# A change to a kernel

A Trainium2 kernel in raw Bass for eight cores. Each change is traced through the code before it is run; then its result is given, and at the end why.

## The inputs

From the reference program:

~~~python
D_MODEL = 1024
BATCH = 8
SEQ = 2048
DEPTH = 4
CHUNK = 64
Q_BLOCK = 128
EPS = 1e-6
NEG_INF = -1e30
FOX_HEADS = 8
FOX_HEAD_DIM = 64
FOX_WIDTH = FOX_HEADS * FOX_HEAD_DIM
CONV_WIDTH = D_MODEL - FOX_WIDTH
CONV_TAPS = 3
FOX_GATE_BIAS_MEAN = 2.0
AB_IN_COLS = 3 * FOX_WIDTH + FOX_HEADS + 3 * CONV_WIDTH
HGRN_HEADS = 8
HGRN_HEAD_DIM = D_MODEL // HGRN_HEADS
HGRN_WIDTH = HGRN_HEADS * HGRN_HEAD_DIM
C_IN_COLS = 4 * HGRN_WIDTH
FFN_HIDDEN = -(-8 * D_MODEL // (3 * 256)) * 256
N_AB_LAYERS = (DEPTH + 1) // 2
N_C_LAYERS = DEPTH // 2
kernel_name = "hybrid_fox_shortconv_hgrn2_trunk"
def setup_inputs(seed: int = 0) -> dict:
    key = jax.random.key(seed)
    ks = jax.random.split(key, 14)
    f32 = jnp.float32
    def w(k, shape, fan_in):
        return jax.random.normal(k, shape, f32) * (fan_in ** -0.5)
    def gain(k, shape):
        return 1.0 + 0.02 * jax.random.normal(k, shape, f32)
    return {
        "x": jax.random.normal(ks[0], (BATCH, SEQ, D_MODEL), f32),
        "norm_mix": gain(ks[1], (DEPTH, D_MODEL)),
        "norm_ffn": gain(ks[2], (DEPTH, D_MODEL)),
        "final_norm": gain(ks[3], (D_MODEL,)),
        "ab_w_in": w(ks[4], (N_AB_LAYERS, D_MODEL, AB_IN_COLS), D_MODEL),
        "fox_f_bias": FOX_GATE_BIAS_MEAN + 0.5 * jax.random.normal(ks[5], (N_AB_LAYERS, FOX_HEADS), f32),
        "conv_w": w(ks[6], (N_AB_LAYERS, CONV_TAPS, CONV_WIDTH), CONV_TAPS),
        "ab_w_out": w(ks[7], (N_AB_LAYERS, D_MODEL, D_MODEL), D_MODEL),
        "c_w_in": w(ks[8], (N_C_LAYERS, D_MODEL, C_IN_COLS), D_MODEL),
        "c_lower_bounds": 0.5 * jax.random.normal(ks[9], (N_C_LAYERS, HGRN_WIDTH), f32),
        "c_head_norm": gain(ks[10], (N_C_LAYERS, HGRN_WIDTH)),
        "c_w_out": w(ks[11], (N_C_LAYERS, HGRN_WIDTH, D_MODEL), HGRN_WIDTH),
        "ffn_w_in": w(ks[12], (DEPTH, D_MODEL, 2 * FFN_HIDDEN), D_MODEL),
        "ffn_w_out": w(ks[13], (DEPTH, FFN_HIDDEN, D_MODEL), FFN_HIDDEN),
    }
~~~

## The kernel

This version passes the check below. Parts that the changes do not touch are left out, as marked.

~~~python
import contextlib
import numpy as np
import concourse.bass as bass
import concourse.mybir as mybir
from concourse.bass_utils import run_bass_kernel_spmd
F32 = mybir.dt.float32
BF16 = mybir.dt.bfloat16
AF = mybir.ActivationFunctionType
ALU = mybir.AluOpType
S = 2048
D = 1024
NKC = 8
# ... lines 13 to 19 left out
NUNITS = 22
# ... lines 21 to 24 left out
C_GFIN = 64
C_CONVW = 72
C_CLB = 96
C_HNORM = 112
C_FBIAS = 128
NSMALL = 136
# ... lines 31 to 33 left out
DV_NFB = 48
NDERIV = 56
K_IDENT = 0
K_ONES = 128
K_MASKNEG = 256
# ... lines 39 to 42 left out
    def __init__(self, nc, es, name):
        self.sem = es.enter_context(nc.semaphore(name))
        self.cnt = 0
        self.name = name
class Eng(SemObj):
    def __init__(self, nc, es, name, h, skip_self=False):
        super().__init__(nc, es, "s_" + name)
        self.h = h
        self.waited = {}
        self.skip_self = skip_self
class Res:
    __slots__ = ("name", "writers", "readers")
    def __init__(self, name):
        self.name = name
        self.writers = {}
        self.readers = {}
class Buf:
    def __init__(self, ap, res):
        self.ap = ap
        self.res = list(res)
class Tracker:
    def __init__(self):
        self.plan = False
    @staticmethod
    def _merge(deps, d):
        for so, v in d.items():
            if deps.get(so, 0) < v:
                deps[so] = v
    def _wait(self, eng, reads, writes):
# ... lines 72 to 77 left out
        for so, v in deps.items():
            if so is eng and eng.skip_self:
                continue
            if eng.waited.get(so, 0) >= v:
                continue
            eng.h.wait_ge(so.sem, v)
            eng.waited[so] = v
    def op(self, eng, fn, reads=(), writes=()):
# ... lines 86 to 88 left out
        inst = fn()
# ... lines 90 to 95 left out
    def dma(self, q, so, fn, reads=(), writes=()):
# ... lines 97 to 99 left out
        inst = fn()
        so.cnt += 16
        inst.then_inc(so.sem, 16)
# ... lines 103 to 108 left out
    for it in items:
# ... lines 110 to 117 left out
def build(layers, final, n_ab, n_c, n_ffn, comps=("mix", "ffn")):
    nc = bass.Bass("TRN2", target_bir_lowering=False)
    es = contextlib.ExitStack()
    T = Tracker()
    def dram(name, shape, kind="ExternalInput"):
        return nc.dram_tensor(name, list(shape), F32, kind=kind).ap()
    xT_d = dram("xT", [D, S])
# ... lines 125 to 131 stand in the diff
    ab_out_d = dram("ab_out", [max(n_ab, 1), 4, 128, 8 * 256])
    c_q_d = dram("c_q", [max(n_c, 1), 8, 128, NKC * 128])
    c_f_d = dram("c_f", [max(n_c, 1), 8, 128, NKC * 128])
    c_g_d = dram("c_g", [max(n_c, 1), 8, 128, NKC * 128])
# ... lines 136 to 139 left out
    chl_d = nc.dram_tensor("chl_scr", [8, 3, S], BF16, kind="Internal").ap()
    with es:
        def sb(name, shape, dt):
            return es.enter_context(nc.sbuf_tensor(name, list(shape), dt))
        xT = sb("xT_sb", [128, NKC, S], F32)
        hT = sb("hT_sb", [128, NKC, S], BF16)
        ring = sb("ring", [128, RING_BYTES // 2], BF16)
        U = sb("U", [128, NUNITS, S], BF16)
        small = sb("small_sb", [128, NSMALL], F32)
        deriv = sb("deriv_sb", [128, NDERIV], F32)
# ... lines 150 to 152 left out
        ps = es.enter_context(nc.psum_tensor("ps", [128, 8, 512], F32))
        psf = ps[:, :, :].rearrange("p b c -> p (b c)")
        PE = Eng(nc, es, "pe", nc.tensor, skip_self=True)
        ACT = Eng(nc, es, "act", nc.scalar)
        DVE = Eng(nc, es, "dve", nc.vector)
        POOL = Eng(nc, es, "pool", nc.gpsimd)
        SP = Eng(nc, es, "sp", nc.sync)
        ring_sems = [SemObj(nc, es, f"ring{i}") for i in range(RING_SEMS)]
        ring_sem_res = [Res(f"ringsem{i}") for i in range(RING_SEMS)]
        sem_xc = [SemObj(nc, es, f"xload{c}") for c in range(8)]
        sem_wo = [SemObj(nc, es, f"wout{c}") for c in range(4)]
# ... lines 164 to 166 left out
        sem_rows = [SemObj(nc, es, f"rows{i}") for i in range(8)]
        sem_chlw = SemObj(nc, es, "chlw")
        x_res = [[Res(f"x{c}_{t}") for t in range(4)] for c in range(NKC)]
        h_res = [[Res(f"h{c}_{t}") for t in range(4)] for c in range(NKC)]
        ht_res = [[h_res[c][t] for c in range(NKC)] for t in range(4)]
        Uf = U[:, :, :].rearrange("p a b -> p (a b)")
        u_res = [Res(f"u{i}") for i in range(NUNITS * 4096 // GRAN)]
        bank = [Res(f"bank{i}") for i in range(8)]
        ring_res = [Res(f"ring{i}") for i in range(RING_BYTES // GRAN)]
        small_res = Res("small")
        deriv_res = Res("deriv")
        cst_res = Res("cst")
# ... lines 179 to 184 stand in the diff
            if dt == F32:
                ap = ap.bitcast(F32)
            if shape is not None:
                ap = ap.rearrange(shape[0], **shape[1])
            return Buf(ap, u_res[off // GRAN:(off + nbytes - 1) // GRAN + 1])
        def ubuf(u0, n, dt=BF16, parts=128, shape=None):
            return abuf(u0 * 4096, n * 4096, dt, parts, shape)
        ident = cst[:, K_IDENT:K_IDENT + 128]
        onesb = cst[:, K_ONES:K_ONES + 128]
        maskneg = cst[:, K_MASKNEG:K_MASKNEG + 128]
        cmask = cst[:, K_CMASK:K_CMASK + 128]
        scanmask = cst[:, K_SCAN:K_SCAN + 1024]
        def v4(ap):
            return ap.rearrange("p (a b) -> p a b", a=4)
        class WStream:
            def __init__(self):
                self.plan = []
                self.i_issue = 0
                self.i_get = 0
                self.live = []
                self.head = 0
                self.slots = {}
# ... lines 207 to 220 left out
            def _pump(self):
                while self.i_issue < len(self.plan):
# ... lines 223 to 236 left out
                    T.dma(POOL, ring_sems[k], lambda: nc.gpsimd.dma_start(out=dst, in_=src),
# ... lines 238 to 262 left out
        W = WStream()
        def proj_fm(w, c0, m, banks):
            for kc in range(NKC):
                def fn():
                    inst = None
                    for tt in range(4):
                        inst = nc.tensor.matmul(ps[0:m, banks[tt], :], lhsT=w.ap[:, kc, c0:c0 + m],
                                                rhs=hT[:, kc, tt * 512:(tt + 1) * 512],
                                                start=(kc == 0), stop=(kc == NKC - 1))
                    return inst
                T.op(PE, fn, reads=flat_res(w, h_res[kc]), writes=[bank[b] for b in banks])
        def proj_tile(w, c0, m, b, t):
            def fn():
                inst = None
                for kc in range(NKC):
                    inst = nc.tensor.matmul(ps[0:m, b, :], lhsT=w.ap[:, kc, c0:c0 + m],
                                            rhs=hT[:, kc, t * 512:(t + 1) * 512],
                                            start=(kc == 0), stop=(kc == NKC - 1))
                return inst
            T.op(PE, fn, reads=flat_res(w, ht_res[t]), writes=[bank[b]])
        class Norm:
            def __init__(self, gcol, ssbanks, u0):
                self.sq = [abuf(u0 * 4096 + i * 1024, 1024) for i in range(4)]
                self.rs = [abuf(u0 * 4096 + 4096 + i * 2048, 2048, F32) for i in range(2)]
                self.gcol = gcol
                self.ssbanks = ssbanks
                self.todo = []
# ... lines 290 to 311 left out
            def apply(self, n=NKC):
                while self.todo and n:
# ... lines 314 to 318 left out
                    dst = xT if fin else hT
# ... lines 320 to 325 left out
            def store(self, t, c=0, n=NKC):
                sl = slice(t * 512, (t + 1) * 512)
                T.dma(SP, sem_out, lambda: nc.sync.dma_start(
                    out=yT_d[c * 128:(c + n) * 128, sl].rearrange("(a p) s -> p a s", p=128), in_=xT[:, c:c + n, sl]),
                    reads=[x_res[k][t] for k in range(c, c + n)])
        class Ready:
            def __init__(self):
                self.left = []
            def need(self, t):
                while self.left and self.left[0][0] <= t:
                    self.left.pop(0)[1]()
            def hint(self):
# ... lines 338 to 344 stand in the diff
                    nm.ss(t, c)
                nm.apply()
            rd = Ready()
# ... lines 348 to 356 stand in the diff
                self.nb = 0
            def step(self, banks):
                t, dc, ja, jb = self.order.pop(0)
                last = jb == self.nk
                b = banks[self.nb % len(banks)]
                self.nb += 1
                w = self.w(dc // 2)
# ... lines 364 to 374 stand in the diff
                sl = slice(t * 512, (t + 1) * 512)
                T.op(DVE, lambda: nc.vector.tensor_tensor(out=xT[:, dc, sl], in0=xT[:, dc, sl], in1=ps[:, b, :], op=ALU.add),
                     reads=[bank[b], x_res[dc][t]], writes=[x_res[dc][t]])
                if last:
# ... lines 379 to 383 left out
            def run(self, banks):
                while self.order:
                    self.step(banks)
                rd = Ready()
# ... lines 388 to 394 left out
        def load_wout(units, src, first=0):
            out = []
            for dcp in range(first, first + len(units)):
# ... lines 398 to 400 left out
                T.dma(POOL, sem_wo[dcp], lambda: nc.gpsimd.dma_start(out=dst.ap, in_=s_), writes=dst.res)
                out.append(bf)
            return out
        def ffn(gl, fi, rd, gnext):
# ... lines 405 to 408 left out
            for hc in range(NHC):
# ... lines 410 to 440 left out
                if hc == n0 - 1:
                    for dcp in range(4):
                        wo = W.get(("ffn_out", gl, dcp), ffn_out_d[fi, dcp][:, 0:n0 * 256], n0, 256)
                        for dcl in range(2):
                            dc = dcp * 2 + dcl
                            b0 = 4 * dcl
                            for j in range(n0):
                                a = ubuf(j, 1)
                                def fn():
# ... lines 450 to 456 left out
                            T.op(DVE, lambda: nc.vector.tensor_tensor(out=v4(xT[:, dc, :]), in0=v4(xT[:, dc, :]),
                                                                      in1=ps[:, b0:b0 + 4, :], op=ALU.add),
                                 reads=flat_res(bank[b0:b0 + 4], x_res[dc]), writes=x_res[dc])
                        W.release(wo)
            op = OutProj(w2, NHC - n0, act, gnext, [6, 7], 20)
# ... lines 462 to 678 stand in the diff
            VO0, AB0, BB0, CB0 = 0, 32 * KB, 40 * KB, 48 * KB
            QT0, KT0, G0 = 56 * KB, 61 * KB, 65 * KB
            KD0, O20, DM0, W0, SB0 = 72 * KB, 73 * KB, 74 * KB, 76 * KB, 78 * KB
            RS0, OG0, KE0 = 80 * KB, 82 * KB, 86 * KB
# ... lines 683 to 685 left out
            AB, BB, CB = [abuf(o, 8 * KB, F32) for o in (AB0, BB0, CB0)]
            CB3 = CB.ap.rearrange("p (c t) -> p c t", t=128)
            QT = lambda h, q: quarter(QT0, (4 * h + q) % 5)
            G = lambda h, q: quarter(G0, (4 * h + q) % 7)
            KT = lambda q: quarter(KT0, q)
            VO = lambda h, q: quarter(VO0 + h * 4096, q)
# ... lines 692 to 695 left out
            pend = []
# ... lines 697 to 707 left out
            def flush():
                while pend:
                    e, eb = pend.pop(0)
                    e(eb)
# ... lines 712 to 729 left out
                def evac(b, q):
                    dst = quarter(AB0, q, 1, F32)
                    T.op(ACT, lambda: nc.scalar.activation(out=dst.ap, in_=ps[:, b, :], func=AF.Sigmoid),
                         reads=[bank[b]], writes=dst.res)
                return proj_items("c_f", c_f_d[ci, h], h, evac)
            def g_items(h):
                def evac(b, q):
                    dst = G(h, q)
                    T.op(ACT, lambda: nc.scalar.activation(out=dst.ap, in_=ps[:, b, :], func=AF.Silu),
                         reads=[bank[b]], writes=dst.res)
# ... lines 740 to 742 left out
                def evac(b, q):
                    dst = QT(h, q)
                    e = quarter(BB0, q, 1, F32)
                    T.op(DVE, lambda: nc.vector.scalar_tensor_tensor(out=dst.ap, in0=ps[:, b, :], scalar=noml,
                                                                     in1=e.ap, op0=ALU.mult, op1=ALU.mult),
                         reads=flat_res(bank[b], e, deriv_res), writes=dst.res)
# ... lines 749 to 769 left out
                    def evac(b, t2=t2):
                        o = Uf[:, 2 * pair * 2048:(2 * pair + 2) * 2048].rearrange("p (a x) -> p a x", a=2)[
                            :, :, t2 * 256:(t2 + 1) * 256]
                        res = [r for a in range(2) for r in abuf((2 * pair + a) * 4096 + t2 * 512, 512).res]
                        T.op(ACT, lambda: nc.scalar.copy(out=o, in_=ps[:, b, :].rearrange("p (a x) -> p a x", a=2)),
                             reads=[bank[b]], writes=res)
# ... lines 776 to 863 left out
                def fn():
                    inst = None
                    for i in range(n):
                        inst = nc.tensor.matmul(ps[:, 6, i * 128:(i + 1) * 128], lhsT=kd.ap[:, i * 128:(i + 1) * 128],
                                                rhs=v.ap[:, i * 128:(i + 1) * 128], start=True, stop=True)
                    return inst
# ... lines 870 to 1012 left out
        one_ap = deriv[:, NDERIV - 2:NDERIV - 1]
        def setup():
            T.dma(SP, sem_misc, lambda: nc.sync.dma_start(out=small[:, :], in_=small_d[:, :]), writes=[small_res])
            T.dma(POOL, sem_cst, lambda: nc.gpsimd.dma_start(out=cst[:, :], in_=const_d[:, :]), writes=[cst_res])
            for t in range(4):
                for k in range(2):
                    T.dma(SP, sem_xc[2 * t + k], lambda: nc.sync.dma_start(
# ... lines 1020 to 1054 left out
        T.plan = True
        body()
        T.plan = False
# ... lines 1058 to 1069 left out
    tt = np.arange(1024)[None, :]
    c[:, K_SCAN:K_SCAN + 1024] = np.broadcast_to((tt % 128) != 64, (128, 1024))
    return c
def _pack_small(inp):
    sm = np.zeros((128, NSMALL), np.float32)
# ... lines 1075 to 1079 left out
        for tap in range(3):
# ... lines 1081 to 1085 left out
def _ktile(w, cols):
    n, k, m = w.shape
    t = w.reshape(n, k // 128, 128, m // cols, cols).transpose(0, 3, 2, 1, 4)
    return np.ascontiguousarray(t.reshape(n, m // cols, 128, (k // 128) * cols))
def _prep_weights(inp):
# ... lines 1091 to 1104 stand in the diff
        "c_v": _ktile(cw[:, :, 2048:3072], 256), "c_g": _ktile(cw[:, :, 3072:4096], 128),
        "c_out": _ktile(inp["c_w_out"], 256),
        "ffn_in": _ktile(fin, 256), "ffn_out": _ktile(inp["ffn_w_out"], 256),
    }
_NC_CACHE = {}
def run_layers(xT_list, inp, wts, layer_ids, final, comps=("mix", "ffn")):
    n_ab = sum(1 for l in layer_ids if l % 2 == 0)
# ... lines 1112 to 1120 left out
    key = (tuple(layer_ids), final, tuple(comps))
    if key not in _NC_CACHE:
        _NC_CACHE[key] = build(layers, final, n_ab, n_c, n_f, comps)
    nc = _NC_CACHE[key]
    ab_ids = [l // 2 for l in layer_ids if l % 2 == 0] or [0]
    c_ids = [l // 2 for l in layer_ids if l % 2 == 1] or [0]
    f_ids = list(layer_ids)
# ... lines 1128 to 1134 stand in the diff
    in_maps = [dict(shared, xT=xT_list[b]) for b in range(NCORES)]
    res = run_bass_kernel_spmd(nc, in_maps, core_ids=list(range(NCORES)))
    return [np.asarray(r["yT"]) for r in res.results]
def kernel(**inputs):
# ... lines 1139 to 1143 left out
    return np.stack([y.T for y in yT], axis=0).astype(np.float32)
~~~

## The check

Each version is built for the chip and then run in the instruction-level simulator with its race detector on. The run must end, and the outputs must be finite and agree with the reference within bounds. A version can fail by a data race, a semaphore race, a deadlock, NaN or inf, wrong values, a read of memory that it has not written, or a refusal by the build. The simulator fills memory that was never written with NaN and refuses most reads of bytes that still belong to an earlier tile.

## Change 1, to the kernel above

~~~diff
--- before.py
+++ after.py
@@ -125,7 +125,8 @@
     yT_d = dram("yT", [D, S], kind="ExternalOutput")
     small_d = dram("small", [128, NSMALL])
     const_d = dram("consts", [128, NCONST])
-    ab_att_d = dram("ab_att", [max(n_ab, 1), 4, 128, NKC * 384])
+    ab_qk_d = dram("ab_qk", [max(n_ab, 1), 4, 128, NKC * 256])
+    ab_v_d = dram("ab_v", [max(n_ab, 1), 2, 128, NKC * 256])
     ab_f_d = dram("ab_f", [max(n_ab, 1), 128, NKC * 8])
     ab_cx_d = dram("ab_cx", [max(n_ab, 1), 4, 128, NKC * 256])
     ab_cb_d = dram("ab_cb", [max(n_ab, 1), 4, 128, NKC * 128])
@@ -179,6 +180,7 @@
         hmid_res = Res("hmid")
         gsc_res = [Res("gsc0"), Res("gsc1")]
         chl_dram_res = Res("chl_dram")
+        pool_ser = Res("pool_ser")
         def abuf(off, nbytes, dt=BF16, parts=128, shape=None):
             assert off % 4 == 0 and off + nbytes <= NUNITS * 4096
             ap = Uf[0:parts, off // 2:(off + nbytes) // 2]
@@ -338,7 +340,7 @@
                 if len(self.left) == 1:
                     self.left.pop(0)[1]()
         def first_norm(gcol):
-            nm = Norm(gcol, [6, 7], 20)
+            nm = Norm(gcol, [2, 3], 13)
             def tile(t):
                 for c in range(NKC):
                     nm.square(t, c)
@@ -348,9 +350,10 @@
             rd.left = [(t, lambda t=t: tile(t)) for t in range(4)]
             return rd
         class OutProj:
-            def __init__(self, w, nk, rhs, gcol, ssbanks, u0, order=None):
+            def __init__(self, w, nk, rhs, gcol, ssbanks, u0, order=None, jmap=None):
                 self.w = w if callable(w) else (lambda p: w[p])
                 self.nk, self.rhs = nk, rhs
+                self.jmap = jmap or list(range(nk))
                 self.order = order or [(t, dc, 0, nk) for t in range(4) for dc in range(NKC)]
                 self.nm = Norm(gcol, ssbanks, u0)
                 self.i = 0
@@ -364,11 +367,11 @@
                 cs = slice((dc % 2) * 128, (dc % 2) * 128 + 128)
                 parts = [(ja, jb - 1), (jb - 1, jb)] if dc == 0 and jb - ja > 1 else [(ja, jb)]
                 for j0, j1 in parts:
-                    rr = [self.rhs(j, t) for j in range(j0, j1)]
+                    rr = [self.rhs(self.jmap[j], t) for j in range(j0, j1)]
                     def fn():
                         inst = None
                         for j in range(j0, j1):
-                            inst = nc.tensor.matmul(ps[:, b, :], lhsT=w.ap[:, j, cs], rhs=rr[j - j0].ap,
+                            inst = nc.tensor.matmul(ps[:, b, :], lhsT=w.ap[:, self.jmap[j], cs], rhs=rr[j - j0].ap,
                                                     start=(j == ja), stop=(j == jb - 1))
                         return inst
                     T.op(PE, fn, reads=flat_res(w, rr), writes=[bank[b]])
@@ -462,217 +465,287 @@
             return op.run([0, 1, 2, 3, 4, 5])
         def fox_layer(gl, ai, rd, gnext):
             gj = gl // 2
-            bout = [ubuf(13 + j, 1) for j in range(4)]
-            aout = [ubuf(17 + j, 1) for j in range(4)]
-            F0 = ubuf(0, 2, F32, parts=8)
-            F1 = ubuf(2, 2, F32, parts=8)
-            ones1 = ubuf(4, 1, BF16, parts=8)
-            chl = ubuf(5, 3, BF16, parts=8, shape=("p (a b) -> p a b", dict(a=3)))
-            w = W.get(("ab_f", gl), ab_f_d[ai], NKC, 8)
-            wcx0 = W.get(("ab_conv_cx", gl, 0), ab_cx_d[ai, 0], NKC, 256)
-            for t in range(3):
+            KB = 1024
+            qa = lambda h: abuf((h % 4) * 4 * KB, 4 * KB)
+            ka = lambda h: abuf((16 + (h % 4) * 4) * KB, 4 * KB)
+            vp = lambda p: abuf((32, 38, 32, 44)[p] * KB, 6 * KB, shape=("p (a b) -> p a b", dict(a=16)))
+            PT = [abuf((50 + i) * KB, KB) for i in range(4)]
+            rb = abuf(54 * KB, 2 * KB, F32)
+            TY = [abuf(o * KB, 2 * KB, F32) for o in (56, 85)]
+            Z = abuf(58 * KB, 514 * 4, F32)
+            bout = lambda j, t: abuf((61 + 4 * j if j < 3 else 4) * KB + t * KB, KB)
+            aout = lambda j, t: abuf((73 + 4 * j if j < 3 else 0) * KB + t * KB, KB)
+            F0, F1 = abuf(8 * KB, 8 * KB, F32, parts=8), abuf(24 * KB, 8 * KB, F32, parts=8)
+            ones1 = abuf(44 * KB, KB, BF16, parts=8)
+            chl = abuf(73 * KB, 12 * KB, BF16, parts=8, shape=("p (a b) -> p a b", dict(a=3)))
+            pend = []
+            nbank = [0]
+            def pump(fl):
+                if not fl:
+                    return
+                mm, evac = fl.pop(0)
+                b = 5 + nbank[0] % 3
+                nbank[0] += 1
+                mm(b)
+                pend.append((evac, b))
+                if len(pend) > 1:
+                    e, eb = pend.pop(0)
+                    e(eb)
+            def flush():
+                while pend:
+                    e, eb = pend.pop(0)
+                    e(eb)
+            def lazy(key, src, cols, uses):
+                st = {"n": uses}
+                def use():
+                    if "w" not in st:
+                        st["w"] = W.get(key, src, NKC, cols)
+                    return st["w"]
+                def done():
+                    st["n"] -= 1
+                    if st["n"] == 0:
+                        W.release(st["w"])
+                return use, done
+            def item(wd, c0, m, t, evac):
+                use, done = wd
+                def mm(b):
+                    proj_tile(use(), c0, m, b, t)
+                    done()
+                return (mm, lambda b: evac(b, t))
+            nfb = deriv[0:8, DV_NFB + gj:DV_NFB + gj + 1]
+            def f_evac(b, t):
+                sl = slice(t * 512, (t + 1) * 512)
+                T.op(ACT, lambda: nc.scalar.activation(out=F0.ap[:, sl], in_=ps[0:8, b, :], func=AF.Exp, scale=-1.0, bias=nfb),
+                     reads=flat_res(bank[b], deriv_res), writes=F0.res)
+                T.op(ACT, lambda: nc.scalar.activation(out=F0.ap[:, sl], in_=F0.ap[:, sl], func=AF.Ln, scale=1.0,
+                                                       bias=one_ap[0:8, :]),
+                     reads=flat_res(F0, deriv_res), writes=F0.res)
+            def f_chain(t):
+                sl = slice(t * 512, (t + 1) * 512)
+                init = 0.0 if t == 0 else F1.ap[:, t * 512 - 1:t * 512]
+                T.op(DVE, lambda: nc.vector.tensor_tensor_scan(out=F1.ap[:, sl], data0=ones1.ap, data1=F0.ap[:, sl], initial=init,
+                                                               op0=ALU.mult, op1=ALU.subtract),
+                     reads=flat_res(ones1, F0, F1), writes=F1.res)
+                prev, rest = F1, F0
+                for k in range(3):
+                    T.op(DVE, lambda: nc.vector.tensor_copy(out=chl.ap[:, k, sl], in_=prev.ap[:, sl]), reads=prev.res,
+                         writes=chl.res)
+                    if k < 2:
+                        T.op(DVE, lambda: nc.vector.tensor_tensor(out=F0.ap[:, sl], in0=prev.ap[:, sl], in1=chl.ap[:, k, sl],
+                                                                  op=ALU.subtract),
+                             reads=flat_res(prev, chl), writes=F0.res)
+                        prev = F0
+            def rows(h):
+                T.dma(SP, sem_rows[(h % 4) * 2], lambda: nc.sync.dma_start(out=qa(h).ap[64:67, :], in_=chl_d[h, :, :]),
+                      reads=[chl_dram_res], writes=qa(h).res)
+                T.dma(SP, sem_rows[(h % 4) * 2 + 1], lambda: nc.sync.dma_start(out=ka(h).ap[67:70, :], in_=chl_d[h, :, :]),
+                      reads=[chl_dram_res], writes=ka(h).res)
+            def fixed_rows(h):
+                T.op(POOL, lambda: nc.gpsimd.memset(qa(h).ap[64:70, :], -1.0), writes=qa(h).res + [pool_ser])
+                T.op(POOL, lambda: nc.gpsimd.memset(ka(h).ap[64:70, :], 1.0), writes=ka(h).res + [pool_ser])
+            def fixed_ones(p):
+                T.op(POOL, lambda: nc.gpsimd.memset(vp(p).ap[:, :, 64:128], 1.0), writes=vp(p).res + [pool_ser])
+            def qk_items(g):
+                wd = lazy(("ab_qk", gl, g), ab_qk_d[ai, g], 256, 8)
+                def evac(b, t, which):
+                    for hh in range(2):
+                        dst = (ka if which else qa)(2 * g + hh)
+                        o, i_ = dst.ap[0:64, t * 512:(t + 1) * 512], ps[hh * 64:hh * 64 + 64, b, :]
+                        if which == 0:
+                            T.op(DVE, lambda: nc.vector.tensor_scalar(out=o, in0=i_, scalar1=0.125, scalar2=None, op0=ALU.mult),
+                                 reads=[bank[b]], writes=dst.res)
+                        else:
+                            T.op(DVE, lambda: nc.vector.tensor_copy(out=o, in_=i_), reads=[bank[b]], writes=dst.res)
+                fl = []
+                for t in range(4):
+                    for which in range(2):
+                        fl.append(item(wd, which * 128, 128, t, lambda b, t, which=which: evac(b, t, which)))
+                return fl
+            def v_items(pp):
+                use, done = lazy(("ab_v", gl, pp), ab_v_d[ai, pp], 256, 8)
+                fl = []
+                for t2 in range(8):
+                    def mm(b, t2=t2):
+                        w = use()
+                        def fn():
+                            inst = None
+                            for k in range(2):
+                                tt = 2 * t2 + k
+                                for kc in range(NKC):
+                                    inst = nc.tensor.matmul(ps[:, b, k * 256:(k + 1) * 256],
+                                                            lhsT=hT[:, kc, tt * 128:(tt + 1) * 128], rhs=w.ap[:, kc, :],
+                                                            start=(kc == 0), stop=(kc == NKC - 1))
+                            return inst
+                        T.op(PE, fn, reads=flat_res(w, ht_res[t2 // 2]), writes=[bank[b]])
+                        done()
+                    def evac(b, t2=t2):
+                        for a in range(2):
+                            v = vp(2 * pp + a)
+                            i4 = ps[:, b, :].rearrange("p (k a e) -> p k a e", k=2, a=4)
+                            for hh in range(2):
+                                T.op(DVE, lambda: nc.vector.tensor_copy(out=v.ap[:, 2 * t2:2 * t2 + 2, hh * 128:hh * 128 + 64],
+                                                                        in_=i4[:, :, 2 * a + hh, :]),
+                                     reads=[bank[b]], writes=v.res)
+                    fl.append((mm, evac))
+                return fl
+            def conv_items(j):
+                wcx = lazy(("ab_cx", gl, j), ab_cx_d[ai, j], 256, 8)
+                wcb = lazy(("ab_cb", gl, j), ab_cb_d[ai, j], 128, 4)
+                cw = lambda tap: small[:, C_CONVW + (gj * 3 + tap) * 4 + j:C_CONVW + (gj * 3 + tap) * 4 + j + 1]
+                def ec(b, t):
+                    ty = TY[t % 2]
+                    T.op(ACT, lambda: nc.scalar.copy(out=ty.ap, in_=ps[:, b, :]), reads=[bank[b]], writes=ty.res)
+                def ex(b, t):
+                    ty = TY[t % 2]
+                    if t == 0:
+                        T.op(DVE, lambda: nc.vector.memset(Z.ap[:, 0:2], 0.0), writes=Z.res)
+                    else:
+                        T.op(DVE, lambda: nc.vector.tensor_copy(out=Z.ap[:, 0:2], in_=Z.ap[:, 512:514]), reads=Z.res,
+                             writes=Z.res)
+                    T.op(DVE, lambda: nc.vector.tensor_tensor(out=Z.ap[:, 2:514], in0=ty.ap, in1=ps[:, b, :], op=ALU.mult),
+                         reads=flat_res(ty, bank[b], Z), writes=Z.res)
+                def eb(b, t):
+                    ty = TY[t % 2]
+                    T.op(DVE, lambda: nc.vector.tensor_scalar(out=ty.ap, in0=Z.ap[:, 0:512], scalar1=cw(0), scalar2=None,
+                                                              op0=ALU.mult),
+                         reads=flat_res(Z, small_res), writes=ty.res)
+                    for tap in (1, 2):
+                        T.op(DVE, lambda: nc.vector.scalar_tensor_tensor(out=ty.ap, in0=Z.ap[:, tap:tap + 512], scalar=cw(tap),
+                                                                         in1=ty.ap, op0=ALU.mult, op1=ALU.add),
+                             reads=flat_res(Z, ty, small_res), writes=ty.res)
+                    bo = bout(j, t)
+                    T.op(DVE, lambda: nc.vector.tensor_tensor(out=bo.ap, in0=ty.ap, in1=ps[:, b, :], op=ALU.mult),
+                         reads=flat_res(ty, bank[b]), writes=bo.res)
+                fl = []
+                for t in range(4):
+                    fl += [item(wcx, 0, 128, t, ec), item(wcx, 128, 128, t, ex), item(wcb, 0, 128, t, eb)]
+                return fl
+            wf = lazy(("ab_f", gl), ab_f_d[ai], 8, 4)
+            T.op(DVE, lambda: nc.vector.memset(ones1.ap, 1.0), writes=ones1.res)
+            ff = [item(wf, 0, 8, t, f_evac) for t in range(4)]
+            fq = qk_items(0)
+            for h in (0, 1):
+                fixed_rows(h)
+            for p in (0, 1):
+                fixed_ones(p)
+            for t in range(4):
                 rd.need(t)
-                proj_tile(w, 0, 8, t, t)
+                pump(ff)
                 if t == 0:
                     rd.hint()
-                proj_tile(wcx0, 0, 128, 4 + t, t)
-            rd.need(3)
-            proj_tile(w, 0, 8, 3, 3)
-            proj_tile(wcx0, 0, 128, 7, 3)
-            W.release(w)
-            nfb = deriv[0:8, DV_NFB + gj:DV_NFB + gj + 1]
-            T.op(ACT, lambda: nc.scalar.activation(out=v4(F0.ap), in_=ps[0:8, 0:4, :], func=AF.Exp,
-                                                   scale=-1.0, bias=nfb),
-                 reads=flat_res(bank[0:4], deriv_res), writes=F0.res)
-            T.op(ACT, lambda: nc.scalar.activation(out=F0.ap, in_=F0.ap, func=AF.Ln, scale=1.0, bias=one_ap[0:8, :]),
-                 reads=flat_res(F0, deriv_res), writes=F0.res)
-            T.op(DVE, lambda: nc.vector.memset(ones1.ap, 1.0), writes=ones1.res)
-            T.op(DVE, lambda: nc.vector.tensor_tensor_scan(out=F1.ap, data0=ones1.ap, data1=F0.ap, initial=0.0,
-                                                           op0=ALU.mult, op1=ALU.subtract),
-                 reads=flat_res(ones1, F0), writes=F1.res)
-            T.op(DVE, lambda: nc.vector.tensor_copy(out=chl.ap[:, 0, :], in_=F1.ap), reads=F1.res, writes=chl.res)
-            T.op(DVE, lambda: nc.vector.tensor_tensor(out=F0.ap, in0=F1.ap, in1=chl.ap[:, 0, :], op=ALU.subtract),
-                 reads=flat_res(F1, chl), writes=F0.res)
-            T.op(DVE, lambda: nc.vector.tensor_copy(out=chl.ap[:, 1, :], in_=F0.ap), reads=F0.res, writes=chl.res)
-            T.op(DVE, lambda: nc.vector.tensor_tensor(out=F1.ap, in0=F0.ap, in1=chl.ap[:, 1, :], op=ALU.subtract),
-                 reads=flat_res(F0, chl), writes=F1.res)
-            T.op(DVE, lambda: nc.vector.tensor_copy(out=chl.ap[:, 2, :], in_=F1.ap), reads=F1.res, writes=chl.res)
+                pump(fq)
+                f_chain(t)
+                pump(fq)
             T.dma(SP, sem_chlw, lambda: nc.sync.dma_start(out=chl_d[:, :, :], in_=chl.ap), reads=chl.res,
                   writes=[chl_dram_res])
-            T0 = ubuf(0, 2, F32)
-            Zb = Buf(U[:, 2:5, :].rearrange("p a b -> p (a b)").bitcast(F32)[:, 0:S + 2], ubuf(2, 3).res)
-            Yb = ubuf(5, 2, F32)
-            T.op(DVE, lambda: nc.vector.memset(Zb.ap[:, 0:2], 0.0), writes=Zb.res)
-            for j in range(4):
-                gA = [4, 5, 6, 7] if j % 2 == 0 else [0, 1, 2, 3]
-                gB = [0, 1, 2, 3] if j % 2 == 0 else [4, 5, 6, 7]
-                a0, b0 = gA[0], gB[0]
-                if j == 0:
-                    wcx = wcx0
-                else:
-                    wcx = W.get(("ab_conv_cx", gl, j), ab_cx_d[ai, j], NKC, 256)
-                    proj_fm(wcx, 0, 128, gA)
-                proj_fm(wcx, 128, 128, gB)
-                W.release(wcx)
-                T.op(ACT, lambda: nc.scalar.copy(out=v4(T0.ap), in_=ps[:, a0:a0 + 4, :]), reads=bank[a0:a0 + 4],
-                     writes=T0.res)
-                T.op(DVE, lambda: nc.vector.tensor_tensor(out=v4(Zb.ap[:, 2:S + 2]), in0=v4(T0.ap),
-                                                          in1=ps[:, b0:b0 + 4, :], op=ALU.mult),
-                     reads=flat_res(T0, bank[b0:b0 + 4]), writes=Zb.res)
-                wb = W.get(("ab_conv_b", gl, j), ab_cb_d[ai, j], NKC, 128)
-                proj_fm(wb, 0, 128, gA)
-                W.release(wb)
-                cw = lambda tap: small[:, C_CONVW + (gj * 3 + tap) * 4 + j:C_CONVW + (gj * 3 + tap) * 4 + j + 1]
-                T.op(DVE, lambda: nc.vector.tensor_scalar(out=Yb.ap, in0=Zb.ap[:, 0:S], scalar1=cw(0), scalar2=None,
-                                                          op0=ALU.mult),
-                     reads=flat_res(Zb, small_res), writes=Yb.res)
-                T.op(DVE, lambda: nc.vector.scalar_tensor_tensor(out=Yb.ap, in0=Zb.ap[:, 1:S + 1], scalar=cw(1),
-                                                                 in1=Yb.ap, op0=ALU.mult, op1=ALU.add),
-                     reads=flat_res(Zb, Yb, small_res), writes=Yb.res)
-                T.op(DVE, lambda: nc.vector.scalar_tensor_tensor(out=Yb.ap, in0=Zb.ap[:, 2:S + 2], scalar=cw(2),
-                                                                 in1=Yb.ap, op0=ALU.mult, op1=ALU.add),
-                     reads=flat_res(Zb, Yb, small_res), writes=Yb.res)
-                T.op(DVE, lambda: nc.vector.tensor_tensor(out=v4(bout[j].ap), in0=v4(Yb.ap), in1=ps[:, a0:a0 + 4, :],
-                                                          op=ALU.mult),
-                     reads=flat_res(Yb, bank[a0:a0 + 4]), writes=bout[j].res)
-            qaug = [ubuf(i, 1) for i in range(4)]
-            kaug = [ubuf(4 + i, 1) for i in range(4)]
-            vaug = [ubuf(8 + i, 1, shape=("p (a b) -> p a b", dict(a=16))) for i in range(4)]
-            PT = [abuf(12 * 4096 + i * 1024, 1024) for i in range(4)]
-            rb = abuf(21 * 4096, 2048, F32, parts=64)
-            for i in range(4):
-                T.op(DVE, lambda: nc.vector.memset(qaug[i].ap[64:70, :], -1.0), writes=qaug[i].res)
-                T.op(DVE, lambda: nc.vector.memset(kaug[i].ap[64:70, :], 1.0), writes=kaug[i].res)
-                T.op(DVE, lambda: nc.vector.memset(vaug[i].ap[:, :, 64:128], 1.0), writes=vaug[i].res)
+            fv = v_items(0)
+            for _ in range(8):
+                pump(fv)
+            for h in (0, 1):
+                rows(h)
+            for h in (2, 3):
+                fixed_rows(h)
+            fixed_ones(3)
+            op = None
+            wring, wu = [], []
+            def out_item():
+                return ((lambda b: None), (lambda b: None))
+            plan = [qk_items(1) + conv_items(0), None, None, None]
+            c1 = conv_items(1)
+            plan[0] += c1[:4]
+            plan[1] = v_items(1) + qk_items(2) + c1[4:]
+            plan[2] = qk_items(3) + conv_items(2)
+            plan[3] = conv_items(3)
+            extra = [0, 0, 0, 16]
+            steps = []
+            for h in range(8):
+                for qt in range(4):
+                    for j in range(4 * qt + 4):
+                        r = j - 4 * qt
+                        steps.append((h, qt, j, 128 * r if r > 0 else 0, r >= 0))
             sbanks = [0, 1, 2]
-            def pair_fillers(g):
-                s2 = (g % 2) * 2
-                watt = W.get(("ab_att", gl, g), ab_att_d[ai, g], NKC, 384)
-                fl = []
-                for which, c0, dst in ((0, 0, qaug), (1, 128, kaug)):
-                    for half in range(2):
-                        for kc in range(NKC):
-                            def fn(kc=kc, half=half, c0=c0):
-                                def mm():
-                                    inst = None
-                                    for t2 in range(2):
-                                        tt = half * 2 + t2
-                                        inst = nc.tensor.matmul(ps[:, 5 + t2, :], lhsT=watt.ap[:, kc, c0:c0 + 128],
-                                                                rhs=hT[:, kc, tt * 512:(tt + 1) * 512],
-                                                                start=(kc == 0), stop=(kc == NKC - 1))
-                                    return inst
-                                T.op(PE, mm, reads=flat_res(watt, h_res[kc]), writes=bank[5:7])
-                            fl.append(fn)
-                        for hh in range(2):
-                            def fe(hh=hh, half=half, which=which, dst=dst):
-                                o = dst[s2 + hh].ap[0:64, half * 1024:(half + 1) * 1024].rearrange("p (a b) -> p a b", a=2)
-                                i_ = ps[hh * 64:hh * 64 + 64, 5:7, :]
-                                if which == 0:
-                                    T.op(DVE, lambda: nc.vector.tensor_scalar(out=o, in0=i_, scalar1=0.125, scalar2=None,
-                                                                              op0=ALU.mult),
-                                         reads=bank[5:7], writes=dst[s2 + hh].res)
-                                else:
-                                    T.op(DVE, lambda: nc.vector.tensor_copy(out=o, in_=i_),
-                                         reads=bank[5:7], writes=dst[s2 + hh].res)
-                            fl.append(fe)
-                for qd in range(4):
-                    for t4 in range(4):
-                        def fv(qd=qd, t4=t4):
-                            tt = qd * 4 + t4
-                            def mm():
-                                inst = None
-                                for kc in range(NKC):
-                                    inst = nc.tensor.matmul(ps[:, 7, t4 * 128:(t4 + 1) * 128],
-                                                            lhsT=hT[:, kc, tt * 128:(tt + 1) * 128],
-                                                            rhs=watt.ap[:, kc, 256:384],
-                                                            start=(kc == 0), stop=(kc == NKC - 1))
-                                return inst
-                            T.op(PE, mm, reads=flat_res(watt, h_res), writes=[bank[7]])
-                        fl.append(fv)
-                    for hh in range(2):
-                        def fve(qd=qd, hh=hh):
-                            o = vaug[s2 + hh].ap[:, qd * 4:(qd + 1) * 4, 0:64]
-                            i_ = ps[:, 7, :].rearrange("p (a b) -> p a b", a=4)[:, :, hh * 64:(hh + 1) * 64]
-                            T.op(DVE, lambda: nc.vector.tensor_copy(out=o, in_=i_), reads=[bank[7]],
-                                 writes=vaug[s2 + hh].res)
-                        fl.append(fve)
-                for hh in range(2):
-                    def fr(hh=hh):
-                        h = 2 * g + hh
-                        T.dma(SP, sem_rows[(s2 + hh) * 2],
-                              lambda: nc.sync.dma_start(out=qaug[s2 + hh].ap[64:67, :], in_=chl_d[h, :, :]),
-                              reads=[chl_dram_res], writes=qaug[s2 + hh].res)
-                        T.dma(SP, sem_rows[(s2 + hh) * 2 + 1],
-                              lambda: nc.sync.dma_start(out=kaug[s2 + hh].ap[67:70, :], in_=chl_d[h, :, :]),
-                              reads=[chl_dram_res], writes=kaug[s2 + hh].res)
-                    fl.append(fr)
-                fl.append(lambda: W.release(watt))
-                return fl
-            steps = []
-            for qt in range(4):
-                for j in range(4 * qt + 4):
-                    r = j - 4 * qt
-                    steps.append((qt, j, 128 * r if r > 0 else 0, r >= 0))
-            for f in pair_fillers(0):
-                f()
-            for g in range(4):
-                if g == 3:
-                    wout = load_wout([0, 1, 4, 5], lambda dcp: ab_out_d[ai, dcp])
-                fillers = pair_fillers(g + 1) if g < 3 else []
-                for hh in range(2):
-                    h = 2 * g + hh
-                    i = (g % 2) * 2 + hh
-                    deferred = []
-                    def emit_s(si):
-                        qt, j, off, diag = steps[si]
-                        sbk = sbanks[si % 3]
-                        def fn():
-                            inst = nc.tensor.matmul(ps[:, sbk, off:512], lhsT=kaug[i].ap[0:70, j * 128:(j + 1) * 128],
-                                                    rhs=qaug[i].ap[0:70, qt * 512 + off:(qt + 1) * 512],
-                                                    start=True, stop=(not diag))
-                            if diag:
-                                inst = nc.tensor.matmul(ps[:, sbk, off:off + 128], lhsT=ident, rhs=maskneg,
-                                                        start=False, stop=True)
-                            return inst
-                        T.op(PE, fn, reads=flat_res(kaug[i], qaug[i], cst_res), writes=[bank[sbk]])
-                    def emit_norm(qt):
-                        ob = 3 + qt % 2
-                        T.op(ACT, lambda: nc.scalar.activation(out=rb.ap, in_=ps[64:128, ob, :], func=AF.Ln),
-                             reads=[bank[ob]], writes=rb.res)
-                        T.op(ACT, lambda: nc.scalar.activation(out=rb.ap, in_=rb.ap, func=AF.Exp, scale=-1.0),
-                             reads=rb.res, writes=rb.res)
-                        T.op(DVE, lambda: nc.vector.tensor_tensor(
-                            out=aout[h // 2].ap[(h % 2) * 64:(h % 2) * 64 + 64, qt * 512:(qt + 1) * 512],
-                            in0=ps[0:64, ob, :], in1=rb.ap, op=ALU.mult),
-                            reads=flat_res(bank[ob], rb), writes=aout[h // 2].res)
-                    emit_s(0)
-                    emit_s(1)
-                    for si, (qt, j, off, diag) in enumerate(steps):
-                        if si + 2 < len(steps):
-                            emit_s(si + 2)
-                        sbk = sbanks[si % 3]
-                        pt = PT[si % 4]
-                        ob = 3 + qt % 2
-                        T.op(ACT, lambda: nc.scalar.activation(out=pt.ap[:, off:512], in_=ps[:, sbk, off:512],
-                                                               func=AF.Exp),
-                             reads=[bank[sbk]], writes=pt.res)
-                        if fillers:
-                            fillers.pop(0)()
-                        T.op(PE, lambda: nc.tensor.matmul(ps[:, ob, off:512], lhsT=vaug[i].ap[:, j, :],
-                                                          rhs=pt.ap[:, off:512], start=(j == 0), stop=(j == 4 * qt + 3)),
-                             reads=flat_res(pt, vaug[i]), writes=[bank[ob]])
-                        deferred = [(d - 1, q) for d, q in deferred]
-                        while deferred and deferred[0][0] <= 0:
-                            emit_norm(deferred.pop(0)[1])
-                        if j == 4 * qt + 3:
-                            deferred.append((2, qt))
-                    for _, q in deferred:
-                        emit_norm(q)
-                for f in fillers:
-                    f()
-            rhs = lambda j, t: abuf((17 + j if j < 4 else 9 + j) * 4096 + t * 1024, 1024)
-            op = OutProj(wout, 8, rhs, gnext, [6, 7], 8)
-            return op.run([0, 1, 2, 3, 4, 5])
+            def emit_s(si):
+                h, qt, j, off, diag = steps[si]
+                sbk = sbanks[si % 3]
+                k_, q_ = ka(h), qa(h)
+                def fn():
+                    inst = nc.tensor.matmul(ps[:, sbk, off:512], lhsT=k_.ap[0:70, j * 128:(j + 1) * 128],
+                                            rhs=q_.ap[0:70, qt * 512 + off:(qt + 1) * 512],
+                                            start=True, stop=(not diag))
+                    if diag:
+                        inst = nc.tensor.matmul(ps[:, sbk, off:off + 128], lhsT=ident, rhs=maskneg,
+                                                start=False, stop=True)
+                    return inst
+                T.op(PE, fn, reads=flat_res(k_, q_, cst_res), writes=[bank[sbk]])
+            def emit_norm(h, qt):
+                ob = 3 + qt % 2
+                lo, hi = slice(0, 64), slice(64, 128)
+                so, sm = (lo, hi) if h % 2 == 0 else (hi, lo)
+                ao = aout(h // 2, qt)
+                T.op(ACT, lambda: nc.scalar.activation(out=rb.ap[so, :], in_=ps[sm, ob, :], func=AF.Ln),
+                     reads=[bank[ob]], writes=rb.res)
+                T.op(ACT, lambda: nc.scalar.activation(out=rb.ap[so, :], in_=rb.ap[so, :], func=AF.Exp, scale=-1.0),
+                     reads=rb.res, writes=rb.res)
+                T.op(DVE, lambda: nc.vector.tensor_tensor(out=ao.ap[so, :], in0=ps[so, ob, :], in1=rb.ap[so, :], op=ALU.mult),
+                     reads=flat_res(bank[ob], rb), writes=ao.res)
+            emit_s(0)
+            emit_s(1)
+            deferred = []
+            for si, (h, qt, j, off, diag) in enumerate(steps):
+                g, r = si // 80, si % 80
+                if r == 0 and g < 3:
+                    for hn in (2 * g + 2, 2 * g + 3):
+                        if g > 0:
+                            rows(hn)
+                if r == 0 and g == 0:
+                    for hn in (2, 3):
+                        rows(hn)
+                if r == 0 and g == 3:
+                    wu += load_wout([4, 5], lambda dcp: ab_out_d[ai, dcp], 2)
+                    op = OutProj(lambda p: wring[p] if p < 2 else wu[p - 2], 8,
+                                 lambda jj, t: aout(jj, t) if jj < 4 else bout(jj - 4, t), gnext, [7], 32 * KB // 4096,
+                                 [(t, dc, 0, 7) for t in range(2) for dc in range(8)]
+                                 + [(t, dc, 7, 8) for t in range(2) for dc in range(8)]
+                                 + [(t, dc, 0, 8) for t in range(2, 4) for dc in range(8)], [4, 5, 6, 7, 0, 1, 2, 3])
+                if si + 2 < len(steps):
+                    emit_s(si + 2)
+                sbk = sbanks[si % 3]
+                pt = PT[si % 4]
+                ob = 3 + qt % 2
+                T.op(ACT, lambda: nc.scalar.activation(out=pt.ap[:, off:512], in_=ps[:, sbk, off:512], func=AF.Exp),
+                     reads=[bank[sbk]], writes=pt.res)
+                total = len(plan[g]) + extra[g]
+                if r == 0:
+                    done_, tot_ = 0, total
+                want = (r + 1) * tot_ // 80
+                while done_ < want:
+                    done_ += 1
+                    if plan[g]:
+                        pump(plan[g])
+                    elif op is not None:
+                        if not wring:
+                            flush()
+                            for p in range(2):
+                                wring.append(W.get(("ab_out", gl, p), ab_out_d[ai, p], 8, 256))
+                        op.step([5, 6])
+                v = vp(h // 2)
+                vs = slice(0, 128) if h % 2 == 0 else slice(64, 192)
+                T.op(PE, lambda: nc.tensor.matmul(ps[:, ob, off:512], lhsT=v.ap[:, j, vs],
+                                                  rhs=pt.ap[:, off:512], start=(j == 0), stop=(j == 4 * qt + 3)),
+                     reads=flat_res(pt, v), writes=[bank[ob]])
+                deferred = [(d - 1, a, q) for d, a, q in deferred]
+                while deferred and deferred[0][0] <= 0:
+                    emit_norm(*deferred.pop(0)[1:])
+                if j == 4 * qt + 3:
+                    deferred.append((2, h, qt))
+                if r == 79 and g < 3:
+                    flush()
+            for _, a, q in deferred:
+                emit_norm(a, q)
+            rd = op.run([0, 1, 2, 5, 6])
+            for w in wring:
+                W.release(w)
+            return rd
         def hgrn_layer(gl, ci, rd, gnext):
             gj = gl // 2
             KB = 1024
@@ -1091,14 +1164,14 @@
     ab = inp["ab_w_in"]
     n_ab = ab.shape[0]
     sp = lambda a, b, g, c: ab[:, :, a:b].reshape(n_ab, D, g, c)
-    att = np.concatenate([sp(0, 512, 4, 128), sp(512, 1024, 4, 128), sp(1024, 1536, 4, 128)], axis=3)
+    qk = np.concatenate([sp(0, 512, 4, 128), sp(512, 1024, 4, 128)], axis=3)
     cx = np.concatenate([sp(2056, 2568, 4, 128), sp(2568, 3080, 4, 128)], axis=3)
     cw = inp["c_w_in"]
     fw = inp["ffn_w_in"]
     n_f = fw.shape[0]
     fin = fw.reshape(n_f, D, 2, NHC, 128).transpose(0, 1, 3, 2, 4).reshape(n_f, D, NHC * 256)
     return {
-        "ab_att": _ktile(att.reshape(n_ab, D, 1536), 384), "ab_f": _ktile(ab[:, :, 1536:1544], 8)[:, 0],
+        "ab_qk": _ktile(qk.reshape(n_ab, D, 1024), 256), "ab_v": _ktile(ab[:, :, 1024:1536], 256), "ab_f": _ktile(ab[:, :, 1536:1544], 8)[:, 0],
         "ab_cx": _ktile(cx.reshape(n_ab, D, 1024), 256), "ab_cb": _ktile(ab[:, :, 1544:2056], 128),
         "ab_out": _ktile(inp["ab_w_out"], 256),
         "c_q": _ktile(cw[:, :, 0:1024], 128), "c_f": _ktile(cw[:, :, 1024:2048], 128),
@@ -1128,7 +1201,7 @@
     shared = {
         "small": _pack_small(inp), "consts": _consts(),
     }
-    for names, ids in ((("ab_att", "ab_f", "ab_cx", "ab_cb", "ab_out"), ab_ids),
+    for names, ids in ((("ab_qk", "ab_v", "ab_f", "ab_cx", "ab_cb", "ab_out"), ab_ids),
                        (("c_q", "c_f", "c_g", "c_v", "c_out"), c_ids), (("ffn_in", "ffn_out"), f_ids)):
         for nm in names:
             shared[nm] = np.ascontiguousarray(wts[nm][ids])
~~~

### Trace

1. Hunks in order.
- DRAM: `ab_att_d` is split into `ab_qk_d` (4 x 256 columns) and `ab_v_d` (2 x 256).
- `pool_ser` is a new Res.
- `first_norm` moves to banks 2,3 and unit 13 (52–60 KB).
- `OutProj` gains `jmap`.
- `fox_layer` is rewritten: new U map, rotating banks 5–7, projections and conv interleaved with attention, two output weights held in the ring and two in units 4,5.
- Host packing and the name list follow.

2. Host packing. `sp(0,512,4,128)` joined with `sp(512,1024,4,128)` on axis 3 gives 4 x 256 = 1024, so `_ktile(...,256)` yields 4 blocks with q at 0 and k at 128. V gives 2 blocks of 256. Both match the declared shapes, and `which * 128` picks the right half.

3. U map in KB: qa 0–16, ka 16–32, vp 32–38 / 38–44 / 32–38 / 44–50, PT 50–54, rb 54–56, TY 56–58 and 85–87, Z 58 to 60 plus 8 bytes, bout 61–73 and 4–8, aout 73–85 and 0–4. U ends at 88. Early buffers: F0 8–16, F1 24–32, ones1 44–45, chl 73–85. One vp holds 16*192*2 = 6144 bytes and chl 3*2048*2 = 12 KB; both fit exactly.

4. Is the forget chain ordered? At t=0, `pump(ff)` puts f in bank 5 and `pump(fq)` puts q in bank 6, then pops the f evacuation. `f_chain(0)` comes after it, so F0[0:512] is written. At t=1, `pump(ff)` pops the pending k, `pump(fq)` pops f, and `init` reads F1 column 511, written by the previous scan. F0 takes the differences for the chl parts and F1 survives for the next init. DVE does not skip its own semaphore, and F0, F1 and chl are all named. At t=3 the columns end at 2048.

5. Does a norm still in progress clobber chl? The first norm now uses 52–60 KB, which none of F0, F1, chl, ones1, qa/ka 0–1 or vp 0–1 touches. Banks 2,3 are apart from 5–7. For a fox layer after an FFN, that Norm sits at unit 20 (80–88 KB) with banks 6,7, and chl reaches 85 KB. `rd.hint()` runs a single leftover before `f_chain(0)` and before bank 6 is pumped. How many leftovers `run` returns is in omitted lines; nothing printed shows more than one.

6. Fixed rows and ones. `fixed_rows(0..1)` and `fixed_ones(0,1)` come first; `fixed_rows(2..3)` follow the chain that reads F0/F1, and `fixed_ones(3)` follows the ones1 readers. Same-region Res objects order these. `pool_ser` makes each POOL memset wait on the last; POOL was built without `skip_self`. The operands are SBUF, so GpSimd may write them. vp(2) shares vp(0), whose ones columns 64:128 are never overwritten: v evacuations write 0:64 and 128:192.

7. Row DMAs. Heads 0,1 get rows after `v_items(0)`, and heads 2,3 at g=0. Heads 4,5 get them at g=1 r=0, 6,7 at g=2 r=0. Slot 0's last reader, head 0, ended in group 0. Rows 67:70 of qa keep -1 and rows 64:67 of ka keep 1. On `sem_rows` reuse, the second DMA's write waits for PE reads, which had waited for the first DMA's 16.

8. Are projections ready when `emit_s(si+2)` crosses a group? At g=1, r=78 it needs head 4. plan[1] has 8+8+8 = 24 items; `want` reaches 16 at r=53, and the last k evacuation pops one item later, at r=56. plan[0] and plan[2] begin with q/k, so heads 2 and 6 are earlier still. V for group 0: seven of eight items are evacuated before step 0; t2=7 is popped at r=3, and tiles 14,15 are first used at qt=3. `v_items(1)` overwrites vp(0) only in group 1, where heads 2,3 read vp(1). Group 2 reads vp(2), whose last evacuation is popped at r=29 of group 1.

9. Conv split across groups. c1[:4] holds c, x, b of t=0 and c of t=1. The flush leaves TY[1] at 85 KB and Z[512:514] intact until group 1 resumes with x of t=1. Each trip copies Z[512:514] to Z[0:2], writes 2:514, then applies taps on 0, 1, 2. `eb(t)` runs before the next `ex`. This equals the former padded convolution.

10. Head parity. Even heads use vp columns 0:128, so outputs are on partitions 0–63 and sums on 64–127; odd heads use 64:192, reversed. `emit_norm` sets `so, sm` accordingly, and the multiply reads PSUM[so] and rb[so]: one PSUM tensor input, same start. The deferred norm of qt=3 (bank 4) is emitted at step 1 of the next head, before qt=1 starts bank 4 at step 4.

11. PSUM groups. `v_items` runs two column groups one after the other in one bank. The Trainium skill's PSUM page says `first_mm` clears a bank's bits, not data; the k=0 group is complete, so its values stay. Pumped banks are named in reads and writes, so a reused bank waits for its evacuation.

12. Output projection. In group 3, qa slots 0,1 (heads 4,5) are dead, so bout(3) and aout(3) may take 0–8 KB; ka slots 0,1 are dead, so units 4,5 take weights. Total is 12+16 = 28, and steps start after twelve conv items and a flush. Order entry (t,dc,0,7) with jmap covers bout 0–3 and aout 0–2. Is aout(2) complete? Head 5's last norm is emitted at r=1. Part 7 is aout(3), run after the loop and the remaining `emit_norm`. `start=(j == ja)` and `stop=(j == jb-1)` fit both parts; the two partials add into xT once each. Norm runs only on `jb == nk`, so hT is not rewritten while V or conv still reads it. Its buffers, 32–40 KB, cover dead vp(0..2).

13. One summing bank `[7]` and `load_wout(..., 2)` rest on omitted Norm and loader lines. `run` uses 0,1,2,5,6, leaving 7 alone.

14. Ring. Lazy gets occur in the same order in the plan pass and the build. wcx1 and wcb1 stay live across v1 and qk2: 4+2+4+4 = 14 KB. Ring size and release order are omitted. Could waits cycle? The printed `wait_ge` calls name counts of work emitted earlier, so no printed wait closes a loop.

15. Weighing. No printed line shows a fault. The riskiest new access is chl at 73–85 KB against the preceding norm's 80–88 KB; `rd.hint()` before `f_chain(t)` closes it for a single leftover. Remaining doubt lies in the omitted ring and Norm code. The forecast is a pass.

Verdict before the run: it passes the check (chance of passing: 77 in 100).

### Result

The version passed the check. It also gave the right result on a Trainium2 chip.

## Why change 1 passed

A near version failed with a data race:

~~~text
RaceCondition: Serialization hazard (Pool instruction with Q7 core 0 writing SBUF partitions 64-79 then Pool instruction with Q7 core 4 writing SBUF partitions 64-79): the earlier instruction is Pool instruction #9 and engine Pool is only synchronized with Pool instructions through #4 when the current instruction issues; two Q7 cores both reading, or both writing, the same 16 SBUF partitions at the same time can corrupt data and hang the Pool engine (seen on trn2 hardware). Make the Pool engine wait for the earlier instruction's completion before it issues the current one.
Earlier instruction:
[cut]
~~~

From that version to this one:

~~~diff
--- before.py
+++ after.py
@@ -181,4 +181,5 @@
         gsc_res = [Res("gsc0"), Res("gsc1")]
         chl_dram_res = Res("chl_dram")
+        pool_ser = Res("pool_ser")
         def abuf(off, nbytes, dt=BF16, parts=128, shape=None):
             assert off % 4 == 0 and off + nbytes <= NUNITS * 4096
@@ -340,5 +341,5 @@
                     self.left.pop(0)[1]()
         def first_norm(gcol):
-            nm = Norm(gcol, [6, 7], 20)
+            nm = Norm(gcol, [2, 3], 13)
             def tile(t):
                 for c in range(NKC):
@@ -541,8 +542,8 @@
                       reads=[chl_dram_res], writes=ka(h).res)
             def fixed_rows(h):
-                T.op(POOL, lambda: nc.gpsimd.memset(qa(h).ap[64:70, :], -1.0), writes=qa(h).res)
-                T.op(POOL, lambda: nc.gpsimd.memset(ka(h).ap[64:70, :], 1.0), writes=ka(h).res)
+                T.op(POOL, lambda: nc.gpsimd.memset(qa(h).ap[64:70, :], -1.0), writes=qa(h).res + [pool_ser])
+                T.op(POOL, lambda: nc.gpsimd.memset(ka(h).ap[64:70, :], 1.0), writes=ka(h).res + [pool_ser])
             def fixed_ones(p):
-                T.op(POOL, lambda: nc.gpsimd.memset(vp(p).ap[:, :, 64:128], 1.0), writes=vp(p).res)
+                T.op(POOL, lambda: nc.gpsimd.memset(vp(p).ap[:, :, 64:128], 1.0), writes=vp(p).res + [pool_ser])
             def qk_items(g):
                 wd = lazy(("ab_qk", gl, g), ab_qk_d[ai, g], 256, 8)
~~~

The riskiest place is the run of Pool memsets. `fixed_rows` writes partitions 64–69 (`[64:70, :]`), and `fixed_ones` writes all 128. Pool instructions count the Q7 cores from the operand's start partition. Core 0 therefore serves 64–79 in the first kind, and core 4 serves the same group in the second.

The near version's message names that clash: core 0, instruction #9, then core 4, with Pool synchronized only through #4. The part of it printed here gives no code lines; the pair is likely the last memset of `fixed_rows` for heads 0 and 1, then `fixed_ones(0)`. `ka(1)` lies at 20–24 KB and `vp(0)` at 32–38 KB, so no buffer Res links them.

The passing version adds `pool_ser = Res("pool_ser")` and `+ [pool_ser]` to all three memsets. It also moves `first_norm` to banks 2, 3 and unit 13, a change that the message does not bear on. Each then depends on the one before. POOL is built without `skip_self`, so `if so is eng and eng.skip_self` does not skip its own semaphore and `wait_ge` is issued.

The Trainium skill's GPSIMD page says that consecutive Pool instructions are no barrier between cores.

The trace in hindsight. Step 6 holds the deciding line: "`pool_ser` makes each POOL memset wait on the last; POOL was built without `skip_self`". It does not say why the wait is needed: neither the core count from partition 64 nor the overlap with the 128-partition memset appears. Step 15 gives chl as the riskiest access instead, so the real risk was closed without being named.

Step 9's "Each trip copies" leaves out t = 0, where `ex` sets `Z.ap[:, 0:2]` to zero instead.

Steps 5, 13 and 14 rested in part on left-out lines: the leftovers that `run` returns, the Norm and loader bodies, and ring size and release. The pass settles those doubts for this build and these inputs in the simulator; the chip run gave the right result too.

To carry over. When Pool memsets that start at different partitions are issued back to back, count the Q7 cores from each start partition, and where two cores meet on the same 16 partitions look for a wait between them, even if the byte ranges are disjoint.
